# A change to a kernel

A Trainium2 kernel in raw Bass. Each change is traced through the code before it is run; then its result is given, and at the end why.

## The inputs

From the reference program:

~~~python
D_MODEL = 1024
BATCH = 1
SEQ = 2048
DEPTH = 1
N_MIXERS = 2
N_POOL_LAYERS = (DEPTH + N_MIXERS - 1) // N_MIXERS
N_LRU_LAYERS = DEPTH // N_MIXERS
N_META = 16
POOL_WINDOWS = (2, 4, 8, 16)
N_POOL_GROUPS = len(POOL_WINDOWS)
POOL_GROUP = D_MODEL // N_POOL_GROUPS
LRU_WIDTH = D_MODEL
LRU_HEADS = 4
LRU_HEAD_DIM = LRU_WIDTH // LRU_HEADS
LRU_C = 8.0
CONV_WIDTH = 4
CONV_LEFT = 1
N_DIRS = 2
N_EXPERTS = 16
CAPACITY_FACTOR = 2
D_EXPERT = 2048
RMS_EPS = 1e-6
kernel_name = "hybrid_pool_rglru_ec_moe_encoder"
_drawn_inputs = setup_inputs
def setup_inputs(seed: int = 0) -> dict:
    key = jax.random.key(seed)
    ks = jax.random.split(key, 20)
    f32 = jnp.float32
    nrm = lambda k, s: jax.random.normal(k, s, f32)
    R, H, hd = LRU_WIDTH, LRU_HEADS, LRU_HEAD_DIM
    a8 = jax.random.uniform(ks[12], (N_LRU_LAYERS, N_DIRS, R), f32, 0.9, 0.999)
    s = a8 ** (1.0 / LRU_C)
    lam = jnp.log(s) - jnp.log1p(-s)
    return {
        "x": nrm(ks[0], (BATCH, SEQ, D_MODEL)),
        "meta_tokens": nrm(ks[1], (N_META, D_MODEL)),
        "norm_mix": 1.0 + 0.02 * nrm(ks[2], (DEPTH, D_MODEL)),
        "norm_ffn": 1.0 + 0.02 * nrm(ks[3], (DEPTH, D_MODEL)),
        "norm_final": 1.0 + 0.02 * nrm(ks[4], (D_MODEL,)),
        "pool_w": nrm(ks[5], (N_POOL_LAYERS, N_POOL_GROUPS, POOL_GROUP, POOL_GROUP)) * POOL_GROUP ** -0.5,
        "pool_scale": 1.0 + 0.02 * nrm(ks[6], (N_POOL_LAYERS, D_MODEL)),
        "lru_w_in": nrm(ks[7], (N_LRU_LAYERS, D_MODEL, 2 * R)) * D_MODEL ** -0.5,
        "lru_conv_w": nrm(ks[8], (N_LRU_LAYERS, CONV_WIDTH, R)) * CONV_WIDTH ** -0.5,
        "lru_conv_b": 0.01 * nrm(ks[9], (N_LRU_LAYERS, R)),
        "lru_w_gates": nrm(ks[10], (N_LRU_LAYERS, N_DIRS, 2, H, hd, hd)) * hd ** -0.5,
        "lru_b_gates": 0.01 * nrm(ks[11], (N_LRU_LAYERS, N_DIRS, 2, H, hd)),
        "lru_lambda": lam,
        "lru_w_out": nrm(ks[13], (N_LRU_LAYERS, R, D_MODEL)) * R ** -0.5,
        "router_w": nrm(ks[14], (DEPTH, D_MODEL, N_EXPERTS)) * D_MODEL ** -0.5,
        "moe_w_gate": nrm(ks[15], (DEPTH, N_EXPERTS, D_MODEL, D_EXPERT)) * D_MODEL ** -0.5,
        "moe_w_up": nrm(ks[16], (DEPTH, N_EXPERTS, D_MODEL, D_EXPERT)) * D_MODEL ** -0.5,
        "moe_w_down": nrm(ks[17], (DEPTH, N_EXPERTS, D_EXPERT, D_MODEL)) * D_EXPERT ** -0.5,
    }
def setup_inputs(seed=0):
    import zlib
    import numpy as np
    out = dict(_drawn_inputs(seed))
    spreads = {}
    factors = {'meta_tokens': 6.924,
     'norm_mix': 3.501,
     'norm_ffn': 4.969,
     'norm_final': 2.862,
     'pool_scale': 3.45}
    for name, (base, spread) in spreads.items():
        noise = np.random.default_rng([zlib.crc32(name.encode()), seed]).standard_normal(out[name].shape)
        drawn = base * np.exp(spread * noise) if base else spread * noise
        out[name] = __import__('jax').numpy.asarray(drawn.astype(out[name].dtype))
    for name, factor in factors.items():
        out[name] = (out[name] * factor).astype(out[name].dtype)
    return out
~~~

## The kernel

This version passes the check below. Parts that the changes do not touch are left out, as marked.

~~~python
from contextlib import ExitStack
import numpy as np
import concourse.bass as bass
from concourse import mybir
D = 1024
SEQ = 2048
META = 16
T = SEQ + META
NE = 16
CAP = 2 * T // NE
F = 2048
WINDOWS = (2, 4, 8, 16)
# ... lines 13 to 15 left out
P = 128
KD = D // P
KF = F // P
HALO = 8
STEP = P - 2 * HALO
NT = -(-(T - 2 * HALO) // STEP)
LAST = T - P
NFIN = SEQ // P
NEG_SLOT = -1000.0
# ... lines 25 to 30 stand in the diff
UNITS = (float(1 << HALF_BITS), 1.0)
STEPS = tuple(tuple(unit * DIGIT ** (ROUNDS - 1 - j) for j in range(ROUNDS)) for unit in UNITS)
KEYS_V = 10
COUNT_V = 8 * 112
COUNT_A = T - COUNT_V
LEFT = CAP - 256
TOK_BLOCKS = ((0, 128), (128, 128), (256, LEFT))
SMALL_ROWS = KD * LEFT
ROW = 272
PICKED = 256 + SMALL_ROWS
# ... lines 41 to 46 left out
def constant_columns():
    cols = {}
    at = 0
    for name, n in (("pool", 3 * G * P), ("ident", P), ("tri", P), ("same_expert", P), ("first", NE),
                    ("slots", PICKED), ("reset", NE * NT), ("valid", NT), ("valid_m1", NT),
                    ("tok_hi", NT), ("tok_lo", NT), ("chunk", 1), ("fold", NE), ("far", 1), ("tok", NT), ("search", 2 * (ROUNDS + 1))):
        cols[name] = (at, at + n)
        at += n
    return cols, at
def constants():
# ... lines 57 to 61 left out
    for kind, start in enumerate((0, STEP, LAST)):
        for g, win in enumerate(WINDOWS):
# ... lines 64 to 74 left out
    put("first", k[:, None] == np.arange(NE)[None, :])
    slots = np.append(np.arange(256), 256 + np.arange(SMALL_ROWS) % LEFT)
    put("slots", np.broadcast_to(slots - SLOT0, (P, PICKED)))
    reset = np.ones((P, NE, NT))
    reset[:, :, 0] = 0
    put("reset", reset)
# ... lines 81 to 93 left out
    put("far", FAR + k)
    rank = k // NE
    search = np.zeros((P, 2, ROUNDS + 1))
    for half, steps in enumerate(STEPS):
        search[:, half, 0] = rank * steps[0] - UNITS[half] / 2
        for j, step in enumerate(steps):
            below = steps[j + 1] if j + 1 < ROUNDS else 0.0
            search[:, half, j + 1] = rank * (below - step) - step
    put("search", search)
    return a
def encoder_kernel(nc: bass.Bass, x, meta_tokens, norm_mix, norm_ffn, norm_final, pool_w, pool_scale,
# ... lines 105 to 117 left out
    list_rows = nc.dram_tensor("list_rows", [CAP, 2], i32, kind="Internal").ap()
# ... lines 119 to 123 left out
    with ctx:
        def sb(name, shape, dt, where=ctx):
            return where.enter_context(nc.sbuf_tensor(name, shape, dt))
        def sem(name):
            return ctx.enter_context(nc.semaphore(name))
# ... lines 129 to 134 left out
        slot = sb("slot", [P, 20], f32)
        vals = sb("vals", [P, 20, 5], bf16)
        slot_rows = sb("slot_rows", [P, NE, NT], i32)
# ... lines 138 to 141 left out
        far = sb("far", [P, 1], f32)
        listed = sb("listed", [P, 3, 5], f32)
        picked = sb("picked", [P, 2, NE, NT], bf16)
        tile_cum = sb("tile_cum", [P, 2, NE, NT], f32)
        need = sb("need", [P, NE], f32)
        rank = sb("rank", [P, 2, NE, NT], f32)
        chosen = sb("chosen", [P, NE, NT], f32)
        place = sb("place", [P, NE, NT], f32)
        reset = sb("reset", [P, NE * NT], f32)
        chunk = sb("chunk", [P, 1], f32)
# ... lines 152 to 162 stand in the diff
        pw_lo = sb("pw_lo", [P, KD, GD], f32r, phase1)
        nmix = sb("nmix", [P, KD], f32, phase1)
        pscale = sb("pscale", [P, D], f32, phase1)
        nffn = sb("nffn", [P, D], f32, phase1)
        rw = sb("rw", [P, KD, NE], f32, phase1)
        rw_wide = sb("rw_wide", [P, KD, QUAD], f32, phase1)
        partial = sb("partial", [P, 2, P], f32, phase1)
# ... lines 170 to 184 left out
        aff = sb("aff", [P, NT, NE], f32, phase2)
# ... lines 186 to 204 left out
        phase12.close()
        idx = sb("idx", [P, 3], i32)
        gates = sb("gates", [P, 3], f32)
        part = sb("part", [P, 3], f32)
# ... lines 209 to 213 left out
        picks = sb("picks", [P, 20, PICKED], bf16)
        x_hi = sb("x_hi", [P, KD, ROW], f32r)[:, :, 0:CAP]
        x_lo = sb("x_lo", [P, KD, ROW], f32r)[:, :, 0:CAP]
        hid_hi = sb("hid_hi", [P, KF, ROW], f32r)[:, :, 0:CAP]
        hid_lo = sb("hid_lo", [P, KF, ROW], f32r)[:, :, 0:CAP]
        silu = sb("silu", [P, 4, CAP], f32)
        hid = sb("hid", [P, 2, CAP], f32)
        x_rows = sb("x_rows", [P, 3, D], f32)
        y_t = sb("y_t", [P, KD, CAP], f32)
        y_rows = sb("y_rows", [P, 3, D], f32)
        y_left = sb("y_left", [P, KD, LEFT], f32)
        y_small = sb("y_small", [SMALL_ROWS, P], f32)
# ... lines 226 to 234 left out
        bank = ctx.enter_context(nc.psum_tensor("bank", [P, 8, 512], f32))
# ... lines 236 to 243 left out
        def key_columns(i, b):
            if b < 4:
                pieces = [(bank[:, b, :].rearrange("p (c t) -> p c t", c=4)[:, :, HALO:P - HALO],
                           key_t[:, i, 448 * b:448 * b + 448].rearrange("p (c t) -> p c t", c=4))]
            else:
                pieces = [(bank[:, 4, 0:2 * P].rearrange("p (c t) -> p c t", c=2)[:, :, HALO:P - HALO],
                           key_t[:, i, 1792:2016].rearrange("p (c t) -> p c t", c=2)),
                          (bank[:, 4, 3 * P - 40:3 * P], key_t[:, i, 2024:T])]
            if b == 0:
                pieces.append((bank[:, 0, 0:HALO], key_t[:, i, 2016:2024]))
            return pieces
        def two_banks(b):
            return bank[:, b:b + 2, :].rearrange("p a b -> p (a b)")
# ... lines 257 to 308 left out
        picked_done = sem("picked_done")
        vals_done = sem("vals_done")
        prefixed = sem("prefixed")
        split_hi = sem("split_hi")
        split_lo = sem("split_lo")
        picks_done = sem("picks_done")
        listed_ps = sem("listed_ps")
        list_v = sem("list_v")
        list_ready = sem("list_ready")
        list_kept = sem("list_kept")
        aff_saved = sem("aff_saved")
        slotted = sem("slotted")
        list_copied = sem("list_copied")
# ... lines 322 to 328 stand in the diff
        quarters = sem("quarters")
        silu_done = sem("silu_done")
        hid_done = sem("hid_done")
        hid_hi_done = sem("hid_hi_done")
        hid_lo_done = sem("hid_lo_done")
        y_t_done = sem("y_t_done")
# ... lines 335 to 345 left out
        last_setup = sem("last_setup")
        last_placed = sem("last_placed")
        last_added = sem("last_added")
        last_squared = sem("last_squared")
        last_inverted = sem("last_inverted")
        last_scaled = sem("last_scaled")
# ... lines 352 to 357 stand in the diff
        def turned_x(i):
            if i < KD // 2:
                return bank[:, 4 + i, :].rearrange("p (k t) -> p k t", k=2)
            return bank[:, 4, 0:SMALL_ROWS].rearrange("p (k t) -> p k t", k=KD)
        def x_part(x, i):
            return x[:, 2 * i:2 * i + 2, 0:256] if i < KD // 2 else x[:, :, 256:CAP]
# ... lines 364 to 370 left out
        def _(sp):
            def load_tile(t, s, rows=None):
                src = x2[ds(STEP * t - META, P), :] if rows is None else rows
                sp.dma_start(h_in[:, s, :], src).then_inc(loaded_h[s], 16)
# ... lines 375 to 389 left out
            with nc.allow_non_contiguous_dma(reason="a column"):
                sp.dma_start(far[:], consts[:, cols["far"][0]:cols["far"][1]]).then_inc(loaded_c, 16)
            sp.dma_start(reset[:], consts[:, cols["reset"][0]:cols["reset"][1]]).then_inc(loaded_c, 16)
            sp.dma_start(cst[:, POOL_COLS:], consts[:, POOL_COLS:]).then_inc(loaded_c, 16)
            sp.dma_start(nfin[:], norm_final.partition_broadcast(P)).then_inc(loaded_c, 16)
            def tile_out(i0, j, load=None):
                if isinstance(j, int):
# ... lines 397 to 415 left out
            def load_piece(view, e, c, s, down=False):
                src = view[e, :, :, c * 256:(c + 1) * 256] if not down else view
                sp.dma_start(raw[:, s, :].rearrange("p (k f) -> p k f", k=8), src).then_inc(loaded_w[s], 16)
# ... lines 419 to 423 left out
            def gate_up_pieces(e, col, at):
                for n, view in enumerate((gate_v, up_v, gate_v, up_v)):
                    sp.wait_ge(split_lo, at + 2 * n)
                    src = view[ds(e, 1), :, :, ds(col + 256 * (n // 2), 256)]
                    sp.dma_start(raw[:, n, :].rearrange("p (k f) -> p k f", k=8),
                                 src.rearrange("o p k f -> (o p) k f"))\
                      .then_inc(loaded_w[n], 16)
            def expert_pieces(n):
                with sp.Fori(1, 4) as b:
                    gate_up_pieces(n, 512 * b, QE * n + 8 * b - 6)
                for m in range(8):
                    sp.wait_ge(split_lo, QE * n + 32 + 2 * m - 6)
                    src = down_v[ds(n, 1), :, (m % 2) * 8:(m % 2) * 8 + 8, (m // 2) * 256:(m // 2) * 256 + 256]
                    sp.dma_start(raw[:, m % 4, :].rearrange("p (k f) -> p k f", k=8),
                                 src.rearrange("o p k f -> (o p) k f"))\
# ... lines 439 to 444 left out
        def _(pool):
# ... lines 446 to 448 left out
            nc.gpsimd.memset(ones_b[:], 1.0).then_inc(setup_p, 1)
            nc.gpsimd.memset(rw_wide[:], 0.0).then_inc(rw_widened, 1)
            nc.gpsimd.memset(slot[:], NEG_SLOT).then_inc(setup_p, 1)
            nc.gpsimd.memset(vals[:], 0.0).then_inc(setup_p, 1)
            nc.gpsimd.memset(listed[:], 0.0).then_inc(setup_p, 1)
# ... lines 454 to 458 left out
            nc.gpsimd.tensor_copy(tri_b[:], const("tri")).then_inc(setup_p, 1)
            nc.gpsimd.tensor_copy(iota[:], const("slots")).then_inc(setup_p, 1)
            pool.wait_ge(setup_p, 9)
            for k, name in enumerate(("tok_hi", "tok_lo")):
                nc.gpsimd.tensor_copy(vals[:, 0:NT, k], const(name)).then_inc(vals_done, 1)
            nc.gpsimd.tensor_copy(pair_now[:, :, 0], const("tok")).then_inc(list_copied, 1)
# ... lines 465 to 478 stand in the diff
                                        ALU.subtract).then_inc(split_lo, 1)
            pool.wait_ge(aff_turned, 1)
            src = aff[:, 0:NT, 0]
            pool.wait_ge(bits_split, 2)
            for c0 in range(0, NT, 4):
                c1 = min(c0 + 4, NT)
                nc.gpsimd.tensor_copy(key[:, 1, c0:c1], many_keys(1, c0, c1)).then_inc(keyed_p, 1)
            nc.gpsimd.tensor_copy(aff_kept[:].rearrange("p e c -> p c e"), aff[:, 0:NT, :]).then_inc(aff_saved, 1)
            for k in range(3):
                dst = vals[:, 0:NT, 2 + k]
                nc.gpsimd.tensor_copy(dst, src).then_inc(vals_done, 1)
                if k < 2:
                    pool.wait_ge(vals_done, 3 + 2 * k)
                    nc.gpsimd.tensor_tensor(rest[:], src, dst, ALU.subtract).then_inc(vals_done, 1)
                    pool.wait_ge(vals_done, 4 + 2 * k)
                    src = rest[:]
            def send_list(n):
                pool.wait_ge(list_copied, 2 * n + 1)
                nc.gpsimd.tensor_copy(slot_now[:], slot_rows[:, ds(n + 1, 1), :].rearrange("p a c -> p (a c)"))\
# ... lines 498 to 502 left out
                for c in range(NT):
# ... lines 504 to 506 left out
                    pool.indirect_dma_start(list_rows, bass.IndirectOffsetOnAxis(ap=slot_now[:, c:c + 1], axis=0),
                                            pair_now[:, c, :], None, bounds_check=CAP - 1, oob_is_err=False)\
# ... lines 509 to 512 left out
                with nc.allow_non_contiguous_dma(reason="a list of pairs"):
                    pool.dma_start(listed_rows[:, 0:2, :], list_rows[0:256, :].rearrange("(b p) v -> p b v", p=P))\
                        .then_inc(list_read, 16)
                    for t in range(LEFT):
                        pool.dma_start(listed_rows[t:SMALL_ROWS:LEFT, 2, :],
                                       list_rows[256 + t].partition_broadcast(KD)).then_inc(list_read, 16)
            for s in range(2):
# ... lines 520 to 527 stand in the diff
                send_list(n)
                pool.wait_ge(list_ready, 3 * n + 6)
                pool.wait_ge(carrier_set, CARRIES * n + 2 + NT)
                pool.wait_ge(x_turned, XT * n + XT)
                carry_wait()
                gather()
                pool.wait_ge(y_rows_done, 5 * n + 5)
# ... lines 535 to 538 left out
                for b in range(2):
                    pool.indirect_dma_start(h_acc, bass.IndirectOffsetOnAxis(ap=idx_now[:, b:b + 1], axis=0),
                                            y_rows[:, b, :], None, compute_op=ALU.add).then_inc(scattered, 16)
                pool.indirect_dma_start(h_chunks, bass.IndirectOffsetOnAxis(ap=idx_small[0:SMALL_ROWS, :], axis=0),
                                        y_small[:], None, compute_op=ALU.add).then_inc(scattered, 16)
            pool.wait_ge(scattered, 48 * (NE - 1))
            for b, (_, k) in enumerate(TOK_BLOCKS):
                pool.indirect_dma_start(h_rows[0:k, b, :], None, h_acc,
                                        bass.IndirectOffsetOnAxis(ap=idx[0:k, b:b + 1], axis=0))\
# ... lines 548 to 552 left out
            def invert_final(t, s, turns):
                pool.wait_ge(fin_squared, t + 1)
                nc.gpsimd.tensor_tensor(fin[:, s, 1:2], fin[:, s, 0:1], eps_sum[:, 0:1], ALU.add)\
# ... lines 556 to 566 left out
            nc.gpsimd.tensor_tensor(last_ms[:, 0], half_ss[:, 0], half_ss[:, 1], ALU.add).then_inc(last_setup, 1)
            pool.wait_ge(last_setup, 4)
            nc.gpsimd.tensor_tensor(last_ms[:, 1], last_ms[:, 0], eps_sum[:], ALU.add).then_inc(last_setup, 1)
# ... lines 570 to 574 left out
            for b, (_, k) in enumerate(TOK_BLOCKS):
# ... lines 576 to 581 left out
        def _(act):
            def root(dst, src, done):
                nc.scalar.activation(dst, src, ACT.Sqrt, bias=eps[:, 0:1], scale=1.0 / D).then_inc(done, 1)
# ... lines 585 to 595 left out
            def step(i0, j):
                def here(a):
                    return i0 + a in range(NT) or not isinstance(j, int)
# ... lines 599 to 622 left out
            for k in range(0, KD, 4):
# ... lines 624 to 641 left out
            def key_out(i, b):
                act.wait_ge(key_turned, 5 * i + b + 1)
                for src, dst in key_columns(i, b):
                    nc.scalar.activation(dst, src, ACT.Copy).then_inc(key_out_a, 1)
# ... lines 646 to 669 left out
            def load_final(t, s):
                nc.scalar.dma_start(x_rows[:, s, :], h_acc[ds(P * t + META, P), :]).then_inc(fin_loaded[s], 16)
# ... lines 672 to 676 left out
            def store_final(t, s):
                act.wait_ge(fin_scaled, t + 1)
                nc.scalar.dma_start(out[0, ds(P * t, P), :], x_rows[:, s, :]).then_inc(fin_stored[s], 16)
# ... lines 680 to 690 left out
            def round_x(i, done):
                act.wait_ge(x_turned, done)
# ... lines 693 to 717 left out
            def down(n, last=False):
                for q in range(16):
# ... lines 720 to 723 left out
                    if q % 4 >= 2:
# ... lines 725 to 727 left out
                        nc.scalar.activation(y_t[:, m], bank[:, m % 4, 0:CAP], ACT.Copy).then_inc(y_t_done, 1)
# ... lines 729 to 734 left out
            with act.Fori(0, NE - 1) as n:
# ... lines 736 to 740 left out
                for f in range(5):
                    act.wait_ge(y_turned, 5 * n + f + 1)
                    b_, half = f % 2, f // 2
                    if f < 4:
                        dst, src = y_rows[:, b_, half * 512:half * 512 + 512], bank[:, 4 + f, :]
                        gate = gates_now[:, b_:b_ + 1]
                    else:
                        dst, src = y_small[:], bank[0:SMALL_ROWS, 4, 0:P]
                        gate = gates_now[0:SMALL_ROWS, 2:3]
                    nc.scalar.activation(dst, src, ACT.Copy, scale=gate).then_inc(y_rows_done, 1)
# ... lines 751 to 760 left out
        def _(dve):
            nc.vector.memset(eps[:], EPS).then_inc(setup_v, 1)
            def make_band(i0, j, a):
# ... lines 764 to 770 left out
                nc.vector.tensor_scalar(band[:, s % 2, :], const("pool")[:, kind * G * P:(kind + 1) * G * P],
                                        inv1[:, s:s + 1], None, ALU.mult).then_inc(banded, 1)
            def step(i0, j):
# ... lines 774 to 777 left out
                if here(-3):
# ... lines 779 to 782 left out
                    nc.vector.tensor_copy(partial[:, s, :], bank[:, 7, s * P:(s + 1) * P]).then_inc(part_out, 1)
                if here(1):
                    s = (i0 + 1) % 2
                    dve.wait_ge(pooled_hi_done, upto(i0, j, 1))
                    nc.vector.tensor_tensor(pooled_lo[:, s, :], two_banks(0), pooled_hi[:, s, :].bitcast(f32),
                                            ALU.subtract).then_inc(pooled_lo_done, 1)
                if here(-1):
# ... lines 790 to 796 left out
                    nc.vector.scalar_tensor_tensor(out=u_out[:, s % 2, :], in0=h_mid[:, s % 2, :],
                                                   scalar=inv2[:, s:s + 1], in1=nffn[:], op0=ALU.mult,
                                                   op1=ALU.mult).then_inc(normed, 1)
                if here(0):
# ... lines 801 to 805 left out
                    nc.vector.tensor_tensor(h_mid[:, s, :], two_banks(2), h_in[:, i0 % 4, :],
                                            ALU.add).then_inc(mixed, 1)
# ... lines 808 to 810 left out
            for k in range(KD):
                g = k // 2
                nc.vector.scalar_tensor_tensor(out=pw[:, k, :], in0=pw[:, k, :], scalar=nmix[:, k:k + 1],
                                               in1=pscale[:, g * GD:(g + 1) * GD], op0=ALU.mult,
                                               op1=ALU.mult).then_inc(weights_scaled, 1)
            step(-1, 0)
            for k in range(0, KD, 4):
                dve.wait_ge(weights_hi, k // 4 + 1)
                nc.vector.tensor_tensor(pw_lo[:, k:k + 4], pw[:, k:k + 4], pw_hi[:, k:k + 4].bitcast(f32),
                                        ALU.subtract).then_inc(pw_split, 1)
# ... lines 821 to 830 left out
            def link(ins):
                chain[0] += 1
                ins.then_inc(route_v, 1)
                dve.wait_ge(route_v, chain[0])
            def over_experts(ap):
                return ap.unsqueeze(2).broadcast_to([P, NT, NE])
            def by_expert(ap):
                return ap.rearrange("p c e -> p e c")
            dve.wait_ge(setup_p, 8)
            link(nc.vector.tensor_copy(same_b[:], const("same_expert")))
            dve.wait_ge(routed, NT)
            logits = bank[:, 6, 0:NT * NE].rearrange("p (c e) -> p c e", e=NE)
            link(nc.vector.tensor_reduce(peak[:], logits, AX.X, ALU.max))
            nc.vector.tensor_tensor(lg[:], logits, over_experts(peak[:]), ALU.subtract).then_inc(shifted, 1)
            dve.wait_ge(exped, 1)
            link(nc.vector.tensor_reduce(total[:], lg[:], AX.X, ALU.add))
            link(nc.vector.reciprocal(total[:], total[:]))
            link(nc.vector.tensor_tensor(total[:], total[:], const("valid"), ALU.mult))
            link(nc.vector.tensor_tensor(lg[:], lg[:], over_experts(total[:]), ALU.mult))
            nc.vector.tensor_tensor(aff[:, 0:NT, :], lg[:], over_experts(const("valid_m1")), ALU.add)\
              .then_inc(aff_turned, 1)
            dve.wait_ge(aff_turned, 1)
            aff_bits = aff[:].bitcast(i32).rearrange("p c e -> p (c e)")
# ... lines 854 to 857 left out
            for b in range(2):
                dve.wait_ge(key_turned, b + 1)
                for src, dst in key_columns(0, b):
                    nc.vector.tensor_copy(dst, src).then_inc(key_out_v, 1)
            steps = const("search").rearrange("p (h j) -> p h j", h=2)
            def search(half, j):
                g = ROUNDS * half + j
                dve.wait_ge(cand_done, g + 1 + half)
                nc.vector.tensor_tensor(ahead[:], cand[:], steps[:, half, j + 1:j + 2], ALU.add)\
                  .then_inc(looked, 1)
                nc.vector.tensor_scalar(marks_v[:], key_t[:, half, 0:COUNT_V], cand[:, 0:1], None,
                                        ALU.is_ge, ALU.add, accum_out=count[:]).then_inc(counted, 1)
                dve.wait_ge(counted, g + 1)
                nc.vector.tensor_scalar(short[:], count[:], -1.0, CAP - 0.5 - COUNT_A / 2, ALU.mult, ALU.add)\
# ... lines 872 to 874 left out
                nc.vector.tensor_scalar(flag[:], signs[:], -0.5, short[:, 0:1], ALU.mult, ALU.is_ge)\
# ... lines 876 to 878 left out
                nc.vector.scalar_tensor_tensor(out=cand[:], in0=bank[:, 5, 0:1], scalar=STEPS[half][j],
                                               in1=ahead[:], op0=ALU.mult, op1=ALU.add).then_inc(cand_done, 1)
# ... lines 881 to 886 left out
            link(nc.vector.tensor_scalar(middle[:], cand[:], UNITS[0] / 2, None, ALU.add))
            link(nc.vector.tensor_scalar(thr_half[:, 0:1], cand[:], UNITS[0] / 2, None, ALU.add))
            dve.wait_ge(key_out_a, 11)
            for span in (slice(COUNT_V, T), slice(0, COUNT_V)):
                nc.vector.scalar_tensor_tensor(out=key_t[:, 1, span], in0=key_t[:, 0, span],
                                               scalar=middle[:, 0:1], in1=key_t[:, 1, span],
                                               op0=ALU.subtract, op1=ALU.add).then_inc(merged, 1)
# ... lines 894 to 896 left out
                search(1, j)
            dve.wait_ge(cand_done, 2 * ROUNDS + 2)
            link(nc.vector.tensor_scalar(thr_half[:, 1:2], cand[:], UNITS[1] / 2, None, ALU.add))
            link(nc.vector.tensor_tensor(thr_bits[:], thr_half[:, 0:1], thr_half[:, 1:2], ALU.bitwise_or))
            nc.vector.tensor_scalar(thr_diag[:], const("first"), thr_bits[:].bitcast(f32), None, ALU.mult)\
              .then_inc(thr_ready, 1)
# ... lines 903 to 912 stand in the diff
                es = slice(e0, e1)
                for k in range(2):
                    link(nc.vector.tensor_tensor_scan(tile_cum[:, k, es].rearrange("p e c -> p (e c)"),
                                                      reset[:, 0:n], bank[:, 2 + k, span], 0.0,
                                                      ALU.mult, ALU.add))
                for k in range(2):
                    link(nc.vector.tensor_tensor(rank[:, k, es].rearrange("p e c -> p (e c)"), bank[:, k, span],
                                                 tile_cum[:, k, es].rearrange("p e c -> p (e c)"), ALU.add))
                link(nc.vector.tensor_scalar(need[:, es], tile_cum[:, 0, es, NT - 1], -1.0, float(CAP),
                                             ALU.mult, ALU.add))
                need_b = need[:, es].unsqueeze(2).broadcast_to([P, e1 - e0, NT])
                link(nc.vector.tensor_tensor(chosen[:, es], rank[:, 1, es], need_b, ALU.is_lt))
                link(nc.vector.tensor_tensor(chosen[:, es], chosen[:, es], picked[:, 1, es], ALU.mult))
# ... lines 926 to 943 stand in the diff
                                            slot[:, c0 + c:c0 + c + 1], None,
# ... lines 945 to 967 stand in the diff
                nc.vector.tensor_copy(gates[:], listed_rows[:, :, 1].bitcast(f32)).then_inc(list_ready, 1)
            def split_rest(q, a):
                dve.wait_ge(split_hi, q + 1)
                nc.vector.tensor_tensor(w_lo[:, a % 4], quarter_view(a // 2 % 4, a % 2),
                                        w_hi[:, a % 4].bitcast(f32), ALU.subtract).then_inc(split_lo, 1)
            def rest_of_x(i, count_):
                dve.wait_ge(x_hi_done, count_)
                nc.vector.tensor_tensor(x_part(x_lo, i), turned_x(i), x_part(x_hi, i).bitcast(f32),
                                        ALU.subtract).then_inc(x_lo_done, 1)
            dve.wait_ge(vals_done, 7)
# ... lines 978 to 983 stand in the diff
            def final_tile(t, s):
                dve.wait_ge(fin_inverted, t + 1)
                nc.vector.scalar_tensor_tensor(out=x_rows[:, s, :], in0=x_rows[:, s, :],
                                               scalar=fin[:, s, 2:3],
                                               in1=nfin[:], op0=ALU.mult, op1=ALU.mult).then_inc(fin_scaled, 1)
            def gate_up(n, b, with_finals=False):
                for q in range(8):
                    fc = 2 * (q // 4) + q % 2
                    if q % 4 >= 2:
                        dve.wait_ge(quarters, QE * n + 8 * b + q + 1)
                        dve.wait_ge(silu_done, KF * n + 4 * b + fc + 1)
                        nc.vector.tensor_tensor(hid[:, fc % 2], silu[:, fc], bank[:, q % 4, 0:CAP],
                                                ALU.mult).then_inc(hid_done, 1)
                    split_rest(QE * n + 8 * b + q + 3, q + 3)
                    if q % 4 >= 2:
                        dve.wait_ge(hid_hi_done, KF * n + 4 * b + fc + 1)
                        col = ds(4 * b + fc, 1)
                        nc.vector.tensor_tensor(hid_lo[:, col], hid[:, fc % 2:fc % 2 + 1],
                                                hid_hi[:, col].bitcast(f32), ALU.subtract)\
# ... lines 1003 to 1005 left out
            with dve.Fori(0, NE - 1) as n:
                with dve.Fori(0, 4) as b:
                    gate_up(n, b)
                for q in range(16):
                    split_rest(QE * n + 32 + q + 3, q + 3)
                    if q == 0:
                        dve.wait_ge(scattered, 48 * n)
                        dve.wait_ge(y_rows_done, 5 * n)
                        dve.wait_ge(list_ready, 3 * n + 3)
                        nc.vector.tensor_copy(idx_now[:], idx[:]).then_inc(list_kept, 1)
# ... lines 1016 to 1022 left out
                nc.vector.tensor_copy(y_left[:], y_t[:, :, 256:CAP]).then_inc(y_left_done, 1)
            n = NE - 1
            gate_up(n, 0)
            dve.wait_ge(list_ready, 3 * NE)
            nc.vector.tensor_scalar(meta_far[:], idx[:], float(META), 4096.0, ALU.is_lt, ALU.mult)\
              .then_inc(last_placed, 1)
            dve.wait_ge(last_placed, 1)
            nc.vector.scalar_tensor_tensor(out=idx_out[:], in0=idx[:], scalar=-float(META), in1=meta_far[:],
                                           op0=ALU.add, op1=ALU.add).then_inc(last_placed, 1)
            nc.vector.tensor_scalar(nfin[:], nfin[:], float(D) ** 0.5, None, ALU.mult).then_inc(last_placed, 1)
# ... lines 1033 to 1035 left out
            def add_last(f):
                half, b, k = f // 3, f % 3, TOK_BLOCKS[f % 3][1]
                cols_ = slice(half * 512, half * 512 + 512)
                dve.wait_ge(y_turned, 5 * n + f + 1)
                nc.vector.scalar_tensor_tensor(out=y_rows[0:k, b, cols_], in0=bank[0:k, 4 + f % 4, :],
                                               scalar=gates[0:k, b:b + 1], in1=h_rows[0:k, b, cols_],
                                               op0=ALU.mult, op1=ALU.add).then_inc(last_added, 1)
# ... lines 1043 to 1053 left out
            for b, (_, k) in enumerate(TOK_BLOCKS):
                nc.vector.scalar_tensor_tensor(out=y_rows[0:k, b, :], in0=y_rows[0:k, b, :],
                                               scalar=last_inv[0:k, b:b + 1], in1=nfin[0:k, :],
                                               op0=ALU.mult, op1=ALU.mult).then_inc(last_scaled, 1)
        @block.tensor
        def _(pe):
            def mm(dst, lhs, rhs, start, stop):
                return nc.tensor.matmul(dst, lhs, rhs, start=start, stop=stop)
            def turn_block(dst, src):
                n = src.shape[0]
                return nc.tensor.matmul(dst, src, ident[0:n, 0:n], is_transpose=True, start=True, stop=True)
            def turn_rows(i0, j):
# ... lines 1066 to 1069 left out
                for k in range(KD):
                    last = turn_block(bank[:, 4 + k // 4, (k % 4) * P:(k % 4 + 1) * P],
                                      u_out[:, s, k * P:(k + 1) * P])
                last.then_inc(turned, 1)
            def step(i0, j):
                def here(a):
                    return i0 + a in range(NT) or not isinstance(j, int)
                tail = isinstance(j, int) and i0 >= NT
                if tail and here(-2):
                    turn_rows(i0, j)
                if here(1):
# ... lines 1081 to 1084 left out
                    for k in range(KD):
                        g = k // 2
                        last = mm(bank[:, k // 4, (k % 4) * P:(k % 4 + 1) * P], h_in[:, s, k * P:(k + 1) * P],
                                  band[:, s % 2, g * P:(g + 1) * P], True, True)
                    last.then_inc(pooled, 1)
                if here(-3):
# ... lines 1091 to 1096 left out
                    for k in range(KD):
                        quad = slice(QUAD * (k % 4), QUAD * (k % 4) + QUAD)
                        last = mm(bank[quad, 7, s * P:(s + 1) * P], rw_wide[:, k, :], u_t[:, k * P:(k + 1) * P],
                                  k < 4, k >= 4)
                    last.then_inc(part_routed, 1)
                if here(0):
# ... lines 1103 to 1108 left out
                    for g in range(G):
                        dst = bank[:, 2 + g // 2, (g % 2) * GD:(g % 2 + 1) * GD]
                        terms = [(p, w, k) for k in (2 * g, 2 * g + 1)
                                 for p, w in ((pooled_hi, pw_hi), (pooled_hi, pw_lo), (pooled_lo, pw_hi))]
                        for n, (p, w, k) in enumerate(terms):
                            last = mm(dst, p[:, s, k * P:(k + 1) * P], w[:, k, :], n == 0, n == len(terms) - 1)
                    last.then_inc(projected, 1)
                if here(-3):
                    pe.wait_ge(part_out, upto(i0, j, -3))
                    mm(bank[:, 6, ds(NE * (i0 - 3) + (BODY * NE) * j, NE)], partial[:, (i0 - 3) % 2, :],
# ... lines 1119 to 1131 left out
            for i in range(2):
# ... lines 1133 to 1135 left out
                for c in range(NT):
# ... lines 1137 to 1141 left out
                        pe.wait_ge(keyed_a, 1)
                    last = turn_block(bank[:, c // 4, (c % 4) * P:(c % 4 + 1) * P],
                                      key[:, i, c].rearrange("p r e -> p (r e)"))
                    if c % 4 == 3 or c == NT - 1:
                        last.then_inc(key_turned, 1)
            for g in range(2 * ROUNDS):
                pe.wait_ge(flagged, g + 1)
# ... lines 1149 to 1172 stand in the diff
                        last = turn_block(bank[:, 4 + i, at:at + P], x_rows[:, b, k * P:(k + 1) * P])
                last.then_inc(x_turned, 1)
            def turn_left(m):
                pe.wait_ge(x_lo_done, XT * m + 1)
                turn_block(bank[:, 4, 0:P], x_left[:]).then_inc(x_turned, 1)
            def products(dst, slot4, rhs_hi, rhs_lo, start, stop):
                for k in range(8):
                    mm(dst, w_hi[:, slot4, k], rhs_hi[:, k], start and k == 0, False)
                    mm(dst, w_hi[:, slot4, k], rhs_lo[:, k], False, False)
                    last = mm(dst, w_lo[:, slot4, k], rhs_hi[:, k], False, stop and k == 7)
# ... lines 1183 to 1191 stand in the diff
                done = KF * n + 4 * b
                for q in range(8):
                    fc = 2 * (q // 4) + q % 2
                    pe.wait_ge(split_lo, QE * n + 8 * b + q + 1)
                    pe.wait_ge(silu_done if q % 4 < 2 else hid_done, done + max(fc - 1, 0))
                    products(bank[:, q % 4, 0:CAP], q % 4, x_hi, x_lo, True, True).then_inc(quarters, 1)
            def down_quarter(n, q):
# ... lines 1199 to 1207 left out
                half = slice(0, 8) if first_half else slice(8, 16)
                products(bank[:, m % 4, 0:CAP], q % 4, hid_hi[:, half], hid_lo[:, half],
                         first_half, not first_half).then_inc(quarters, 1)
            def turn_y(n, b, half, to):
                s0, k = TOK_BLOCKS[b]
                pe.wait_ge(y_t_done, 8 * n + 4 * half + 4)
                for m in range(4):
                    last = turn_block(bank[0:k, to, m * P:(m + 1) * P], y_t[:, 4 * half + m, s0:s0 + k])
                last.then_inc(y_turned, 1)
            with pe.Fori(0, NE - 1) as n:
                with pe.Fori(0, 4) as b:
                    gate_up(n, b)
# ... lines 1220 to 1226 stand in the diff
                        turn_pair(q - 6, n + 1)
                    if q == 10:
                        turn_left(n + 1)
                pe.wait_ge(x_lo_done, XT * n + 2 * XT)
                for f in range(4):
                    turn_y(n, f % 2, f // 2, 4 + f)
                pe.wait_ge(y_rows_done, 5 * n + 1)
                pe.wait_ge(y_left_done, n + 1)
                turn_block(bank[0:SMALL_ROWS, 4, 0:P], y_left[:].rearrange("p m t -> p (m t)"))\
# ... lines 1236 to 1266 left out
~~~

## The check

Each version is built for the chip and then run in the instruction-level simulator with its race detector on. The run must end, and the outputs must be finite and agree with the reference within bounds. A version can fail by a data race, a semaphore race, a deadlock, NaN or inf, wrong values, a read of memory that it has not written, or a refusal by the build. The simulator fills memory that was never written with NaN and refuses most reads of bytes that still belong to an earlier tile.

## Change 1, to the kernel above

~~~diff
--- before.py
+++ after.py
@@ -25,6 +25,7 @@
 QUAD = 32
 FAR = 4096
 SLOT0 = CAP // 2
+SLOT_SHIFT = 1024.0
 DIGIT = 8
 ROUNDS = 5
 HALF_BITS = 3 * ROUNDS
@@ -152,11 +153,11 @@
         eps = sb("eps", [P, 1], f32)
         carrier = sb("carrier", [P, 2], f32)
         x_left = sb("x_left", [P, P], f32)
+        ones_b = sb("ones_b", [P, P], bf16)
+        tri_b = sb("tri_b", [P, P], bf16)
         phase12 = ExitStack()
         cst = sb("cst", [P, NCONST], f32, phase12)
         ones = sb("ones", [P, P], f32, phase12)
-        ones_b = sb("ones_b", [P, P], bf16, phase12)
-        tri_b = sb("tri_b", [P, P], bf16, phase12)
         phase1 = ExitStack()
         pw = sb("pw", [P, KD, GD], f32, phase1)
         pw_hi = sb("pw_hi", [P, KD, GD], f32r, phase1)
@@ -322,7 +323,7 @@
         list_sent = sem("list_sent")
         list_read = sem("list_read")
         carrier_set = sem("carrier_set")
-        gathered = sem("gathered")
+        gathered = [sem(f"gathered{b}") for b in range(3)]
         x_turned = sem("x_turned")
         x_hi_done = sem("x_hi_done")
         x_lo_done = sem("x_lo_done")
@@ -352,6 +353,7 @@
         last_stored = sem("last_stored")
         block = ctx.enter_context(nc.Block())
         SMALL = 8
+        LIST_BANKS = (6, 7, 4)
         XT = KD // 2 + 1
         READS = 3
         CARRIES = NT + 3
@@ -465,14 +467,16 @@
             def carry_wait():
                 nc.gpsimd.tensor_tensor(carrier[:, 0:1], carrier[:, 1:2], carrier[:, 1:2], ALU.mult)\
                   .then_inc(carrier_set, 1)
-            def gather():
+            def gather(first=False):
                 for b in range(2):
                     pool.indirect_dma_start(x_rows[:, b, :], None, u_rows,
                                             bass.IndirectOffsetOnAxis(ap=idx[:, b:b + 1], axis=0))\
-                        .then_inc(gathered, 16)
+                        .then_inc(gathered[b], 16)
+                if first:
+                    pool.wait_ge(list_ready, 3)
                 pool.indirect_dma_start(x_left[0:SMALL_ROWS, :], None, u_chunks,
                                         bass.IndirectOffsetOnAxis(ap=idx_chunk[0:SMALL_ROWS, :], axis=0))\
-                    .then_inc(gathered, 16)
+                    .then_inc(gathered[2], 16)
             for a in range(3):
                 pool.wait_ge(split_hi, a + 1)
                 nc.gpsimd.tensor_tensor(w_lo[:, a], quarter_view(a // 2, a % 2), w_hi[:, a].bitcast(f32),
@@ -520,8 +524,8 @@
                 tiles = len(range(s, NT, 2))
                 pool.wait_ge(stored_u[s], 16 * tiles)
                 pool.wait_ge(stored_h[s], 16 * tiles)
-            pool.wait_ge(list_ready, 3)
-            gather()
+            pool.wait_ge(list_ready, 1)
+            gather(first=True)
             pool.wait_ge(slotted, 1)
             pool.wait_ge(aff_saved, 1)
             with pool.Fori(0, NE - 1) as n:
@@ -903,10 +907,10 @@
             dve.wait_ge(thr_spread, 1)
             link(nc.vector.tensor_copy(thr[:], bank[:, 5, 0:NE]))
             thr_b = thr[:].unsqueeze(2).broadcast_to([P, NE, NT])
-            nc.vector.tensor_tensor(picked[:, 0], by_expert(aff[:, 0:NT, :]), thr_b, ALU.is_gt)\
-              .then_inc(picked_done, 1)
-            nc.vector.tensor_tensor(picked[:, 1], by_expert(aff[:, 0:NT, :]), thr_b, ALU.is_equal)\
-              .then_inc(picked_done, 1)
+            for es in (slice(0, 1), slice(1, NE)):
+                for k, op in enumerate((ALU.is_gt, ALU.is_equal)):
+                    nc.vector.tensor_tensor(picked[:, k, es], by_expert(aff[:, 0:NT, es]), thr_b[:, es], op)\
+                      .then_inc(picked_done, 1)
             def find_slots(e0, e1):
                 n = (e1 - e0) * NT
                 span = slice(e0 * NT, e1 * NT)
@@ -926,18 +930,28 @@
                 link(nc.vector.tensor_tensor(chosen[:, es], chosen[:, es], picked[:, 0, es], ALU.add))
                 link(nc.vector.tensor_tensor(place[:, es], rank[:, 1, es], need_b, ALU.min))
                 link(nc.vector.tensor_tensor(place[:, es], place[:, es], rank[:, 0, es], ALU.add))
-                if e0 == 0:
-                    link(nc.vector.scalar_tensor_tensor(out=place[:, es], in0=place[:, es],
-                                                        scalar=-NEG_SLOT - SLOT0, in1=chosen[:, es],
-                                                        op0=ALU.add, op1=ALU.mult))
-                    link(nc.vector.tensor_scalar(slot[:, 0:NT], place[:, 0], NEG_SLOT, None, ALU.add))
-                else:
-                    link(nc.vector.scalar_tensor_tensor(out=place[:, es], in0=place[:, es], scalar=far[:, 0:1],
-                                                        in1=chosen[:, es], op0=ALU.subtract, op1=ALU.mult))
-                    nc.vector.tensor_scalar(slot_rows[:, es], place[:, es], far[:, 0:1], None, ALU.add)\
-                      .then_inc(slotted, 1)
+                link(nc.vector.scalar_tensor_tensor(out=place[:, es], in0=place[:, es], scalar=far[:, 0:1],
+                                                    in1=chosen[:, es], op0=ALU.subtract, op1=ALU.mult))
+                nc.vector.tensor_scalar(slot_rows[:, es], place[:, es], far[:, 0:1], None, ALU.add)\
+                  .then_inc(slotted, 1)
+            def find_first_slots():
+                for k in range(2):
+                    link(nc.vector.tensor_tensor_scan(tile_cum[:, k, 0], reset[:, 0:NT], bank[:, 6 + k, 0:NT], 0.0,
+                                                      ALU.mult, ALU.add))
+                link(nc.vector.tensor_tensor(rank[:, :, 0], bank[:, 4:6, 0:NT], tile_cum[:, :, 0], ALU.add))
+                link(nc.vector.tensor_scalar(need[:, 0:1], tile_cum[:, 0, 0, NT - 1:NT], -1.0, float(CAP),
+                                             ALU.mult, ALU.add))
+                link(nc.vector.scalar_tensor_tensor(out=chosen[:, 0], in0=rank[:, 1, 0], scalar=need[:, 0:1],
+                                                    in1=picked[:, 1, 0], op0=ALU.is_lt, op1=ALU.mult))
+                link(nc.vector.scalar_tensor_tensor(out=chosen[:, 0], in0=chosen[:, 0],
+                                                    scalar=-1.0 - SLOT0 / SLOT_SHIFT, in1=picked[:, 0, 0],
+                                                    op0=ALU.add, op1=ALU.add))
+                link(nc.vector.scalar_tensor_tensor(out=place[:, 0], in0=rank[:, 1, 0], scalar=need[:, 0:1],
+                                                    in1=rank[:, 0, 0], op0=ALU.min, op1=ALU.add))
+                link(nc.vector.scalar_tensor_tensor(out=slot[:, 0:NT], in0=chosen[:, 0], scalar=SLOT_SHIFT,
+                                                    in1=place[:, 0], op0=ALU.mult, op1=ALU.add))
             dve.wait_ge(prefixed, 4)
-            find_slots(0, 1)
+            find_first_slots()
             def pick(c0):
                 for c in range(5):
                     nc.vector.tensor_scalar(picks[:, ds(c0 + c, 1), :], iota[:].unsqueeze(1),
@@ -945,23 +959,27 @@
                                             ALU.is_equal).then_inc(picks_done, 1)
             def read_first_list():
                 dve.wait_ge(listed_ps, 1)
-                nc.vector.tensor_copy(listed[:, 0:2], bank[:, 6, 0:10].rearrange("p (b v) -> p b v", v=5))\
+                nc.vector.tensor_copy(listed[:, 0:2], bank[:, 6:8, 0:5]).then_inc(list_v, 1)
+                dve.wait_ge(list_v, 1)
+                nc.vector.scalar_tensor_tensor(out=idx[:, 0:2], in0=listed[:, 0:2, 0], scalar=16.0,
+                                               in1=listed[:, 0:2, 1], op0=ALU.mult, op1=ALU.add)\
+                  .then_inc(list_ready, 1)
+                nc.vector.tensor_copy(listed[0:SMALL_ROWS, 2], bank[0:SMALL_ROWS, 4, 0:5]).then_inc(list_v, 1)
+                dve.wait_ge(list_v, 2)
+                nc.vector.scalar_tensor_tensor(out=idx[:, 2:3], in0=listed[:, 2, 0:1], scalar=16.0,
+                                               in1=listed[:, 2, 1:2], op0=ALU.mult, op1=ALU.add)\
                   .then_inc(list_v, 1)
-                nc.vector.tensor_copy(listed[0:SMALL_ROWS, 2], bank[0:SMALL_ROWS, 6, 10:15]).then_inc(list_v, 1)
-                dve.wait_ge(list_v, 2)
-                nc.vector.tensor_tensor(part[:], listed[:, :, 4], listed[:, :, 3], ALU.add).then_inc(list_v, 1)
-                nc.vector.scalar_tensor_tensor(out=idx[:], in0=listed[:, :, 0], scalar=16.0,
-                                               in1=listed[:, :, 1], op0=ALU.mult, op1=ALU.add)\
-                  .then_inc(list_ready, 1)
-                dve.wait_ge(list_ready, 1)
+                dve.wait_ge(list_v, 3)
                 nc.vector.scalar_tensor_tensor(out=idx_chunk[:], in0=idx[:, 2:3], scalar=float(KD),
                                                in1=chunk[:], op0=ALU.mult, op1=ALU.add).then_inc(list_ready, 1)
-                dve.wait_ge(list_v, 3)
+                nc.vector.tensor_tensor(part[:], listed[:, :, 4], listed[:, :, 3], ALU.add).then_inc(list_v, 1)
+                dve.wait_ge(list_v, 4)
                 nc.vector.tensor_tensor(gates[:], part[:], listed[:, :, 2], ALU.add).then_inc(list_ready, 1)
             def read_list(m):
                 dve.wait_ge(list_kept, 3 * m)
                 dve.wait_ge(list_read, 16 * READS * m)
-                dve.wait_ge(gathered, 48 * m)
+                for landed in gathered:
+                    dve.wait_ge(landed, 16 * m)
                 nc.vector.tensor_copy(idx[:], listed_rows[:, :, 0]).then_inc(list_ready, 1)
                 nc.vector.scalar_tensor_tensor(out=idx_chunk[:], in0=listed_rows[:, 2, 0:1], scalar=float(KD),
                                                in1=chunk[:], op0=ALU.mult, op1=ALU.add).then_inc(list_ready, 1)
@@ -978,6 +996,7 @@
             for c0 in (0, 5, 10, 15):
                 pick(c0)
             read_first_list()
+            dve.wait_ge(prefixed, 8)
             find_slots(1, NE)
             for i in range(XT):
                 rest_of_x(i, i + 1)
@@ -1149,24 +1168,24 @@
                 mm(bank[:, 5, 0:1], same_b[:], flag[:], True, True).then_inc(summed, 1)
             pe.wait_ge(thr_ready, 1)
             mm(bank[:, 5, 0:NE], ones[:], thr_diag[:], True, True).then_inc(thr_spread, 1)
-            for k in range(2):
-                pe.wait_ge(picked_done, k + 1)
-                src = picked[:, k].rearrange("p e c -> p (e c)")
-                mm(bank[:, k, 0:NT * NE], tri_b[:], src, True, True).then_inc(prefixed, 1)
-                mm(bank[:, 2 + k, 0:NT * NE], ones_b[:], src, True, True).then_inc(prefixed, 1)
+            for i, (e0, e1) in enumerate(((0, 1), (1, NE))):
+                span = slice(e0 * NT, e1 * NT)
+                for k in range(2):
+                    pe.wait_ge(picked_done, 2 * i + k + 1)
+                    src = picked[:, k, e0:e1].rearrange("p e c -> p (e c)")
+                    at = 4 if i == 0 else 0
+                    mm(bank[:, at + 2 + k, span], ones_b[:], src, True, True).then_inc(prefixed, 1)
+                    mm(bank[:, at + k, span], tri_b[:], src, True, True).then_inc(prefixed, 1)
             def make_first_list():
-                for b, (s0, n) in enumerate(TOK_BLOCKS):
-                    if b == 2:
-                        n = SMALL_ROWS
-                    for c in range(NT):
-                        if b == 0 and c % 5 == 0:
-                            pe.wait_ge(picks_done, c + 5)
-                        last = mm(bank[0:n, 6, 5 * b:5 * b + 5], picks[:, c, s0:s0 + n], vals[:, c, :],
+                for c in range(NT):
+                    pe.wait_ge(picks_done, c + 1)
+                    for b, (s0, n) in enumerate(TOK_BLOCKS):
+                        if b == 2:
+                            n = SMALL_ROWS
+                        last = mm(bank[0:n, LIST_BANKS[b], 0:5], picks[:, c, s0:s0 + n], vals[:, c, :],
                                   c == 0, c == NT - 1)
                 last.then_inc(listed_ps, 1)
             def turn_pair(i, m):
-                if i == 2 and isinstance(m, int):
-                    pe.wait_ge(list_v, 2)
                 for k in (2 * i, 2 * i + 1):
                     for b in range(2):
                         at = k % 2 * 256 + b * P
@@ -1183,9 +1202,14 @@
                 return last
             pe.wait_ge(vals_done, 7)
             make_first_list()
-            pe.wait_ge(gathered, 48)
-            for i in range(KD // 2):
-                turn_pair(i, 0)
+            for b in range(2):
+                pe.wait_ge(gathered[b], 16)
+                for k in range(KD):
+                    at = k % 2 * 256 + b * P
+                    last = turn_block(bank[:, 4 + k // 2, at:at + P], x_rows[:, b, k * P:(k + 1) * P])
+                    if b == 1 and k % 2 == 1:
+                        last.then_inc(x_turned, 1)
+            pe.wait_ge(gathered[2], 16)
             turn_left(0)
             pe.wait_ge(x_lo_done, XT)
             def gate_up(n, b):
@@ -1220,7 +1244,8 @@
                 for q in range(16):
                     down_quarter(n, q)
                     if q == 7:
-                        pe.wait_ge(gathered, 48 * n + 96)
+                        for landed in gathered:
+                            pe.wait_ge(landed, 16 * n + 32)
                         turn_pair(0, n + 1)
                         turn_pair(1, n + 1)
                     if 8 <= q < 10:
~~~

### Trace

**1. Hunks in order.**
- Constant `SLOT_SHIFT = 1024.0`.
- `ones_b`, `tri_b` leave `phase12` for the permanent stack.
- `gathered` becomes three semaphores.
- `LIST_BANKS = (6, 7, 4)`.
- `gather(first)` increments `gathered[b]`; the first call waits `list_ready` 3 before the `x_left` gather.
- Pool's wait before the first gather falls from `list_ready` 3 to 1.
- `picked` is made in four pieces: expert 0, then experts 1 to 15.
- The `e0 == 0` branch leaves `find_slots`; `find_first_slots` reads PSUM banks 4 to 7.
- `read_first_list` reads banks 6, 7, then 4, with new `list_v`/`list_ready` counts; `read_list` waits three `gathered`.
- `prefixed` 8 before `find_slots(1, NE)`.
- PE: prefix matmuls in two groups (banks 4–7, then 0–3); the list goes to three banks; `turn_pair` loses `pe.wait_ge(list_v, 2)`; the first transposes go by block b over banks 4–7; the loop waits three `gathered`.

**2. Sizes.** T = 2064, CAP = 258, LEFT = 2, SMALL_ROWS = 16, SLOT0 = 129. NT = ceil(2048/112) = 19. NT·NE = 304 columns, within one 512-column bank. XT = 5.

**3. Moved buffers.** Each is 128 bf16, 256 bytes per partition, so 512 bytes more in the last phase. Growth is small. Pool still fills both under the same names with `memset(ones_b[:], 1.0)` and `tensor_copy(tri_b[:], const("tri"))`. The second prefix group may now run late, beside phase-3 writes, and the permanent placement keeps its weights intact.

**4. Picked pieces.** Do four `picked_done` increments match? PE waits 2i+k+1: 1, 2, 3, 4, in the order DVE issues gt(0), eq(0), gt(1..), eq(1..). Slices `aff[:, 0:NT, es]`, after `by_expert`, give [P, e, NT], matching `thr_b[:, es]`. DVE later writes `picks`, which may lie over `aff`; those writes follow linked DVE instructions that are later than the four reads on a FIFO engine. Counts agree.

**5. Prefix banks.** For i = 0, `bank[:, at + 2 + k, span]` writes 6 and 7, and `bank[:, at + k, span]` writes 4 and 5, columns 0:19. Bank 5 held the spread threshold; DVE copied it under `link` before making `picked`, so `picked_done` orders that. Logits in bank 6 were consumed long before. Waits that free bank 4 from the key copies lie partly in left-out lines. For i = 1 the banks are 0–3, columns 19:304. `prefixed` reaches 4 after group one and 8 after group two, and matmuls complete in order. While DVE reads banks 4–7, PE writes 0–3: distinct banks, so no conflict there. `dve.wait_ge(prefixed, 8)` covers `find_slots(1, NE)`.

**6. Slot arithmetic.** For a chosen token, `chosen` becomes 1 − 1 − 129/1024, and times 1024 plus place gives place − 129, matching `slots - SLOT0`. For an unchosen token the result is place − 1153. Place is min(rank1, need) + rank0, at most about 258, so the slot is at most about −895, below the lowest iota of −129. All exact in fp32. Each DVE instruction here has at most one PSUM tensor input. Column 19 of `slot` keeps the memset's NEG_SLOT. Values hold.

**7. List matmuls.** `pe.wait_ge(picks_done, c + 1)` runs 1 … 19 of 20 increments. Three accumulation groups are interleaved, but in banks 6, 7 and 4, one group per bank. The skill's page on PSUM says a `first_mm` clears bits only in its own bank, so the interleaving is harmless. DVE's reads of banks 4–7 in `find_first_slots` precede `slot`, hence `picks_done`. Ordered.

**8. First list and its counts.** DVE, in order: copy banks 6:8 to `listed` (`list_v` 1); idx 0:2 (`list_ready` 1); copy `bank[0:SMALL_ROWS, 4, 0:5]` (`list_v` 2); idx 2:3 (`list_v` 3); `idx_chunk` (`list_ready` 2); part (`list_v` 4); gates (`list_ready` 3). Each dependent read has its wait. The total of 3 `list_ready` is unchanged, so later `3 * n + 6` waits still fit. The `x_left` gather waits 3, past `idx_chunk`.

**9. Who may overwrite bank 4?** Formerly the list lay in bank 6, and `turn_pair` with i == 2 waited `list_v` 2 before writing that bank; Pool also waited `list_ready` 3 before any gather. Both guards are gone. Now PE does:
`pe.wait_ge(gathered[b], 16)` for b = 0, then k = 0, at = 0: `turn_block(bank[:, 4 + k // 2, at:at + P], ...)`, writing bank 4, all partitions, columns 0:128.

What does `gathered[0]` at 16 imply? Pool issued that gather after `pool.wait_ge(list_ready, 1)`. `list_ready` 1 is raised by the idx 0:2 instruction. The DVE copy out of bank 4 comes after it in the DVE queue and raises `list_v` 2. Pool's wait for `list_ready` 3 sits after both row gathers, so it does not hold back b = 0 or b = 1.

Is there another path? PE's preceding waits are `vals_done` 7 and `picks_done`, both earlier than the copy. After `listed_ps` no PE wait stands before the b = 0 transposes except `gathered[0]`; this part of the code is printed whole. `turn_left(0)` waits `x_lo_done`, but it comes later.

So DVE's read of bank 4, partitions 0:16, columns 0:5, and PE's write of the same bytes have no order. A DMA latency of about 2 µs would normally let the copy win, but that is timing, not a semaphore. The PSUM page also warns that a TensorE write and a VectorE read in one bank and quadrant collide. This is an unordered pair.

**10. Banks 6 and 7.** Their copy is before `list_v` 1, which DVE waits before the idx that raises `list_ready` 1. The chain to `gathered[0]` covers them. Only bank 4 is exposed.

**11. Remaining counts.** `x_turned` rises at b = 1 with k odd, four times, then `turn_left` makes 5 = XT. In the loop each `gathered[b]` is 16 per gather; trip n waits 16n+32, so n = 0 wants two gathers and n = 14 wants 256, sixteen gathers in all. `read_list(m)` waits 16m. No starvation. gate_up's writes of banks 0–3 follow `x_lo_done` 5, which DVE raises after `find_slots(1, NE)`.

**12. Weighing.** Arithmetic, counts and space trace clean. The one fault is step 9: bank 4 of the first list is read by DVE with nothing between that read and PE's first row transpose. The detector works on order, so the forecast is a data race on PSUM bank 4, with values probably right otherwise.

Verdict before the run: it fails with a data race (chance of passing: 6 in 100).

### Result

The version failed with a data race.

~~~text
PsumBankConflict: PSUM bank conflict (core 0): PE WRITE(bank) and the earlier DVE READ(bank) both use PSUM bank 4, partitions 0-31, and nothing orders them: the earlier instruction is DVE instruction #253 and engine PE is only synchronized with DVE instructions through #252.
Prior Instruction I-2224 : DVE TensorCopy out=[dt.float32@listed_set+10:[[15, 16], [1, 5]]] in=[dt.float32@bank_set+2048:[[4096, 16], [1, 5]]]  update:S[list_v]++1
Current Instruction I-3584 :  PE Matmult wait:S[gathered0]>=16 out=[dt.float32@bank_set+2048:[[4096, 128], [1, 128]]] in=[dt.float32@ident_set:[[128, 128], [1, 128]], dt.float32@x_rows_set:[[3072, 128], [1, 128]]] start_tensor_calc=True stop_tensor_calc=True is_transpose=True tile_size=(128, 128) tile_position=(0, 0) 
~~~

## Trying a fix

Step 9 found this fault. DVE #253, I-2224, reads bank 4 and raises `list_v`. PE's I-3584 waits only for `gathered0` at 16, which reaches DVE through #252. PE needs `list_v` at 2 before its first transpose; waiting there keeps Pool's early gathers.

~~~diff
--- before.py
+++ after.py
@@ -1203,4 +1203,5 @@
             pe.wait_ge(vals_done, 7)
             make_first_list()
+            pe.wait_ge(list_v, 2)
             for b in range(2):
                 pe.wait_ge(gathered[b], 16)
~~~

The second `list_v` increment belongs to the bank 4 copy, so the wait orders every later transpose after it. That copy needs only `listed_ps` and the first copy, both already supplied, so no cycle arises. Increments 3 and 4 follow the counted ones on DVE. Banks 6 and 7 were covered already. The remaining risk is a later race hidden by this one, in the interleaved list, the split gathers or left-out lines; the counts traced so far agree. Chance of passing: 88 in 100.

The patched version passed the check.

The run confirms that `pe.wait_ge(list_v, 2)` closes the reported conflict, and the check reports no later fault behind it; the patched version was not run on a chip. The patch cures the fault and keeps Pool's early row gathers and the three banks. The row transposes for banks 5 to 7, which did not need the wait, now stand behind it too. The single run does not prove each hunk of the change alone.

## Why change 1 failed

In the original kernel the list lay in bank 6. Pool's `list_ready` 3 before any gather and PE's `list_v` 2 before pair 2 protected it; this change dropped the second and moved the first behind the row gathers.

The deciding rule comes from the message: two engines on one bank and the same 32 partitions need an order; here nothing orders the two. The PSUM page of the Trainium skill says that such an overlap raises `PSUM_COLLISION` and mostly gives the reader wrong data, so a chip would go wrong if the two met. The DMA page's roughly 2 µs per transfer makes a meeting unlikely.

The trace in hindsight. The forecast was right, and step 9 decided it. Step 10 rightly cleared banks 6 and 7, whose copy precedes the `idx` instruction. Step 5 left the freeing of bank 4 after the key copies to left-out lines; the patched version's pass reports no fault there. That pass also agrees with the arithmetic of step 6 and the counts of steps 8 and 11. No second fault was named.

To carry over. When a wait before a gather is lowered to an earlier count and a PSUM result moves to another bank, check that every read of that bank is still covered by some increment that the next TensorE writer waits for, directly or through another engine: one raised by the read itself, as `list_v` 2 is here, or by an instruction ordered after it.
